# A change to a kernel

A Trainium2 kernel in raw Bass. Each change is traced through the code before it is run; then its result is given, and at the end why.

## The inputs

From the reference program:

~~~python
D_MODEL = 1024
BATCH = 1
SEQ = 256
DEPTH = 2
N_CONV_LAYERS = DEPTH // 2
N_MLA_LAYERS = DEPTH - N_CONV_LAYERS
CONV_WIDTH = 3
V_HEAD_DIM = 128
N_HEADS = D_MODEL // V_HEAD_DIM
QK_NOPE_DIM = 128
QK_ROPE_DIM = 64
KV_LORA_RANK = D_MODEL // 4
Q_LORA_RANK = 3 * D_MODEL // 8
D_FF = -(-8 * D_MODEL // (3 * 256)) * 256
ROPE_THETA = 10000.0
RMS_EPS = 1e-6
Q_BLOCK = 128
DEPTH_2 = 1
EPS = 1e-6
GRID_W = 64
D_MIX = D_MODEL
GLA_HEADS = 4
GLA_DK = 64
GLA_DV = 128
GLA_KEY_WIDTH = GLA_HEADS * GLA_DK
GLA_WIDTH = GLA_HEADS * GLA_DV
GLA_GATE_RANK = 16
GLA_GATE_NORM = 16.0
GLA_CHUNK = 64
ATT_HEADS = 8
ATT_KV_HEADS = 2
ATT_HEAD_DIM = 64
ATT_WIDTH = ATT_HEADS * ATT_HEAD_DIM
ATT_KV_WIDTH = ATT_KV_HEADS * ATT_HEAD_DIM
N_GROUPS = 8
EXPERTS_PER_GROUP = 8
N_EXPERTS = N_GROUPS * EXPERTS_PER_GROUP
TOP_K = 2
D_EXPERT = 512
MOE_BLOCK = 128
D_IN = 2336
_drawn_inputs = setup_inputs
def setup_inputs(seed=0):
    out = dict(first_inputs(seed))
    for name, value in second_inputs(seed + 1).items():
        if name != "x":
            out[name + "_2"] = value
    return out
def setup_inputs(seed=0):
    import zlib
    import numpy as np
    out = dict(_drawn_inputs(seed))
    spreads = {}
    factors = {'conv_ffn_norm_g': 3.571,
     'kv_norm_g': 6.471,
     'kv_latent_norm_g': 5.748,
     'mla_norm_g': 8.0,
     'mla_q_norm_g': 8.0,
     'mla_ffn_norm_g': 3.34,
     'gla_up_fwd_bias_2': 3.766,
     'gla_up_bwd_bias_2': 4.036,
     'gla_out_gain_2': 4.461,
     'q_norm_gain_2': 3.543,
     'k_norm_gain_2': 4.444,
     'att_out_gain_2': 4.831,
     'norm2_gain_2': 2.947,
     'b_group_2': 8.0,
     'b_expert_2': 7.219,
     'final_gain_2': 2.826}
    for name, (base, spread) in spreads.items():
        noise = np.random.default_rng([zlib.crc32(name.encode()), seed]).standard_normal(out[name].shape)
        drawn = base * np.exp(spread * noise) if base else spread * noise
        out[name] = __import__('jax').numpy.asarray(drawn.astype(out[name].dtype))
    for name, factor in factors.items():
        out[name] = (out[name] * factor).astype(out[name].dtype)
    return out
~~~

## The kernel

This version passes the check below. Parts that the changes do not touch are left out, as marked.

~~~python
import concourse.bass as bass
from concourse import mybir
import numpy as np
F32 = mybir.dt.float32
F32R = mybir.dt.float32r
I32 = mybir.dt.int32
U32 = mybir.dt.uint32
ALU = mybir.AluOpType
ACT = mybir.ActivationFunctionType
AX = mybir.AxisListType.X
P = 128
T = 256
TT = T // P
D = 1024
KD = D // P
EPS = 1e-6
# ... lines 17 to 27 left out
AH, AKV, AD = 8, 2, 64
# ... lines 29 to 31 left out
CAP = 32
QUAD = P // CAP
# ... lines 34 to 52 left out
ROWS = {}
_at = 0
N_FIRST = 32
# ... lines 56 to 69 left out
def shape_constants():
    c = np.zeros((P, NCONST), np.float32)
    def put(name, a):
        at, n = CONST[name]
# ... lines 74 to 86 left out
    for tt in range(TT):
        t = tt * P + p
        row, col = (t // 64).astype(np.float32), (t % 64).astype(np.float32)
        ang = np.concatenate([row[:, None] * inv, col[:, None] * inv], axis=1).astype(np.float32)
        at = CONST["ax_cos"][0] + 32 * tt
        c[:, at:at + 32] = np.cos(ang)
        at = CONST["ax_sin"][0] + 32 * tt
# ... lines 94 to 98 left out
def program(nc, a, consts_d, out):
    sems, chained = {}, {}
    def s(name):
        name = chained.get(name, name)
        if name not in sems:
            sems[name] = nc.alloc_semaphore(name)
        return sems[name]
    stages = {}
    for kind, runs in (
            ("acc", [(t, 2) for t in ("cv", "ffn1", "mla", "ffn2", "mix")]),
            ("ssq", [("cv", 2), ("ffn1", 2), ("mla", 2), ("latq", 1), ("latkv", 1), ("ffn2", 2), ("end1", 2), ("n1", 2), ("g", 1), ("a", 1),
                     ("n2", 2), ("end", 2)]),
            ("mean", [("cv", 2), ("ffn1", 1), ("mla", 1), ("latq", 1), ("latkv", 1), ("ffn2", 1), ("end1", 1), ("n1", 1), ("qkn", 1), ("g", 1),
                      ("a", 1), ("n2", 1), ("end", 2)]),
# ... lines 113 to 125 left out
    for sem, runs in (
            ("win_pe", [("logits", 1), ("aqT", 1), ("akT", 1), ("gscores", 1), ("kl_T", 1), ("kv", 1), ("own", 1), ("past", 1)]),
            ("win_dve", [("zt", 1), ("absx", 1), ("gqk_read", 1), ("d1d3", 1), ("qe_ke", 1), ("kl", 1), ("masked", 1), ("states", 1), ("osum", 1)]),
            ("win_act", [("qk_read", 1), ("gate_read", 1), ("softplus", 1), ("sg_read", 1), ("e", 4), ("gv_read", 1), ("klt", 1), ("past_read", 1)])):
# ... lines 130 to 133 left out
    def mark(name, n):
        sem, base = stages.get(name, (name, 0))
        return s(sem), base + n
# ... lines 137 to 148 left out
    at = nc.lookup_mloc(x_slots).addr
# ... lines 150 to 154 left out
    small = sb("small", [P, 256])
    WORK = 14336
    work = sb("work", [P, WORK])
    ps = nc.alloc_psum_tensor("ps", [P, 8, 512], F32)
    def const(name):
        at, n = CONST[name]
        return cst[:, at:at + n]
    ident = const("ident")
    def col(name, i=0):
        return pcol[:, ROWS[name] + i:ROWS[name] + i + 1]
    def wk(at, n):
        assert at + n <= WORK
        return work[:, at:at + n]
    def bank(b, n=512, at=0):
        return ps[:, b, at:at + n]
# ... lines 170 to 176 left out
    def split_hi(act, u, n, i=None):
# ... lines 178 to 181 left out
        act.activation(w_split[:, u % SPLIT, 0, 0:n], raw[:, u % RAW, 0:n], ACT.Copy).then_inc(s("hi_done"), 1)
# ... lines 183 to 188 left out
        at = slice(n * half, n * half + n)
# ... lines 190 to 201 left out
    def keep_busy(pe, n, b):
        for _ in range(n):
            pe.matmul(bank(b), zeros[:, :], zeros[:, None, :].broadcast_to([P, 4, P]), start=True, stop=True, skip_group_check=True)
# ... lines 205 to 217 left out
        for tt in tiles:
# ... lines 219 to 236 left out
        for tt in range(TT):
# ... lines 238 to 281 left out
    SQ = (2048, 8448)
    def square(act, tag, q, tt):
# ... lines 284 to 287 left out
        act.activation(wk(SQ[tag == "n2"], D), x, ACT.Square, accum_out=small[:, tt:tt + 1]).then_inc(s("all_ssq"), 1)
    def norm_act(act, tag, after):
        for tt in range(TT):
            act.wait_ge(*after(tt))
            square(act, tag, tt, tt)
    def tile_rstd_pool(pool, tag, q, tt):
        pool.wait_ge(*mark(f"{tag}_mean", q + 1))
        pool.tensor_tensor(small[:, 4 + tt:5 + tt], small[:, 2 + tt:3 + tt], const("half")[:, 0:1], ALU.pow).then_inc(s("all_rstd"), 1)
    def norm_pool(pool, tag):
        for tt in range(TT):
            tile_rstd_pool(pool, tag, tt, tt)
    def tile_rstd_dve(dve, tag, q, tt):
        dve.wait_ge(*mark(f"{tag}_ssq", q + 1))
        dve.tensor_scalar(small[:, 2 + tt:3 + tt], small[:, tt:tt + 1], 1.0 / D, EPS, ALU.mult, ALU.add).then_inc(s("all_mean"), 1)
        dve.wait_ge(*mark(f"{tag}_rstd", q + 1))
    def normed_rows(dve, tt):
        dve.tensor_scalar(wk(XN + tt * D, D), h[:, tt, :], small[:, 4 + tt:5 + tt], None, ALU.mult).then_inc(s("all_xn"), 1)
    def norm_dve(dve, tag):
        for tt in range(TT):
# ... lines 307 to 309 left out
        for tt in range(TT):
# ... lines 311 to 329 left out
    def add_sums(dve, units_done, prev, split=None):
        for q in range(3):
# ... lines 332 to 341 left out
            dve.tensor_tensor(h[:, tt, at:at + n], h[:, tt, at:at + n], src, ALU.add).then_inc(s("all_h"), 1)
    def both_rstd_dve(dve, tag):
        dve.wait_ge(*mark(f"{tag}_ssq", 2))
        dve.tensor_scalar(small[:, 2:4], small[:, 0:2], 1.0 / D, EPS, ALU.mult, ALU.add).then_inc(s("all_mean"), 1)
        dve.wait_ge(*mark(f"{tag}_rstd", 1))
    def both_rstd_pool(pool, tag, at=4):
        pool.wait_ge(*mark(f"{tag}_mean", 1))
        pool.tensor_tensor(small[:, at:at + 2], small[:, 2:4], const("half")[:, 0:1].broadcast_to([P, 2]), ALU.pow).then_inc(s("all_rstd"), 1)
# ... lines 350 to 352 left out
        for tt in range(TT):
# ... lines 354 to 357 left out
        for tt in range(TT):
# ... lines 359 to 392 left out
    def parameter_columns(pe, part, b):
# ... lines 394 to 398 left out
        pe.transpose(bank(b, n), work[0:n, ROW_AT + P * part:ROW_AT + P * part + P], ident[0:n, 0:n]).then_inc(s("pcol_T"), 1)
# ... lines 400 to 431 left out
        last = by_token(pe, u, ACC, (aT_hi[:, j % 2], aT_lo[:, j % 2]), [0, 1], 2, D, 512, False, j == JC - 1,
                        between=first_rows(pe, "cv", "ffn1") if j == JC - 1 else None)
        last.then_inc(s("used"), 1)
    def conv_act(act):
# ... lines 436 to 441 left out
        for j in range(JC):
# ... lines 443 to 452 left out
            act.activation(wk(CV, 512), bank(conv_bank(j, 0)), ACT.Copy).then_inc(s("cv_c"), 1)
# ... lines 454 to 525 left out
        prev, after = (("cv", "mla"), ("mla", "n1"))[n - 1]
# ... lines 527 to 616 left out
    def rstd_dve(dve, tag, groups, at, n):
# ... lines 618 to 620 left out
        last.then_inc(s("all_mean"), 1)
        dve.wait_ge(*mark(f"{tag}_rstd", 1))
    def rstd_pool(pool, tag, at, n):
        pool.wait_ge(*mark(f"{tag}_mean", 1))
        pool.tensor_tensor(small[:, at + n:at + 2 * n], small[:, at:at + n],
                           const("half")[:, 0:1].broadcast_to([P, n]), ALU.pow).then_inc(s("all_rstd"), 1)
# ... lines 627 to 632 left out
    SCALE = (NOPE + ROPE) ** -0.5
    cos_p = lambda tt: wk(ROT + 32 * tt, 32)
    sin_p = lambda tt: wk(ROT + 64 + 32 * tt, 32)
    def rope_tables_dve(dve):
# ... lines 637 to 640 left out
        for tt in range(TT):
# ... lines 642 to 652 left out
        dve.tensor_scalar(ang, ang, -1.0, float(np.pi / 2), ALU.mult, ALU.add).then_inc(s("angles"), 1)
# ... lines 654 to 668 left out
    def mla_pe(pe):
# ... lines 670 to 722 left out
        def rotated(half, b):
            pe.wait_ge(s("qpe"), half + 1)
# ... lines 725 to 759 left out
        def out_unit(q, tiles=range(TT)):
# ... lines 761 to 773 left out
        for tt in range(TT):
# ... lines 775 to 806 left out
    def mla_act(act):
# ... lines 808 to 813 left out
        def latent_squares(units, b, n, at):
# ... lines 815 to 818 left out
            last.then_inc(s("all_ssq"), 1)
# ... lines 820 to 828 left out
        def queries_read(unit, q, b):
            act.wait_ge(s("used"), unit + 1)
            act.activation(wk(QN + 512 * q, 512), bank(b), ACT.Copy).then_inc(s("qn_read"), 1)
        def keys_read(q, b):
            act.wait_ge(s("keys"), q + 1)
            act.activation(wk(KN + 1024 * q, 1024), ps[:, b:b + 2, :].rearrange("p b n -> p (b n)"), ACT.Copy).then_inc(s("kn_read"), 1)
        def rotated_read(half, b):
            act.wait_ge(s("qpe_T"), half + 1)
            act.activation(wk(QPT + 512 * half, 512), bank(b), ACT.Copy).then_inc(s("qpt"), 1)
        def head(t):
            if t < HEADS:
# ... lines 840 to 843 left out
                for tt, (c0, n) in enumerate(((0, P), (P, T))):
                    last = act.activation(wk(PB + 384 * (t % 2) + c0, n), wk(SM + 384 * (t % 2) + c0, n), ACT.Exp,
                                          bias=small[:, m + 2 + tt:m + 3 + tt], scale=SCALE, accum_out=small[:, m + 4 + tt:m + 5 + tt])
                last.then_inc(s("exps"), 1)
            if 1 <= t <= HEADS:
# ... lines 849 to 852 left out
                act.activation(wk(PT + 384 * (v % 2), 384), bank(2, 384), ACT.Copy).then_inc(s("pt_read"), 1)
            if t >= 2:
                v = t - 2
                act.wait_ge(s("att"), v + 1)
                act.activation(xT_hi[:, v, :], bank(3, T, T * (v % 2)), ACT.Copy).then_inc(s("at_hi"), 1)
# ... lines 858 to 861 left out
        act.activation(wk(KPT, T), bank(3, T), ACT.Copy).then_inc(s("kpt"), 1)
# ... lines 863 to 885 left out
    def mla_dve(dve):
# ... lines 887 to 895 left out
        for tt in range(TT):
# ... lines 897 to 904 left out
        for tt in range(TT):
# ... lines 906 to 910 left out
        for tt in range(TT):
# ... lines 912 to 924 left out
        def head(t):
            if t < HEADS:
# ... lines 927 to 931 left out
                dve.tensor_tensor(sm, bank(t % 2, 384), const("causal"), ALU.add).then_inc(s("sc_read"), 1)
# ... lines 933 to 973 left out
    def end1_dve(dve):
# ... lines 975 to 978 left out
        dve.tensor_scalar(small[:, 2:4], small[:, 0:2], 1.0 / D, EPS, ALU.mult, ALU.add).then_inc(s("all_mean"), 1)
        for tt in range(TT):
            dve.tensor_tensor(h[:, tt, :], h[:, tt, :], wk(GROW, D), ALU.mult).then_inc(s("gained"), 1)
# ... lines 982 to 985 left out
        dve.tensor_scalar(small[:, 22:24], small[:, 20:22], 1.0 / D, EPS, ALU.mult, ALU.add).then_inc(s("all_mean"), 1)
        for tt in range(TT):
# ... lines 988 to 991 left out
    def end1_act(act):
# ... lines 993 to 996 left out
        for tt in range(TT):
            act.wait_ge(s("gained"), tt + 1)
            act.activation(wk(D * tt, D), h[:, tt, :], ACT.Square, accum_out=small[:, 6 + tt:7 + tt]).then_inc(s("all_ssq"), 1)
    def end1_pool(pool):
        both_rstd_pool(pool, "end1")
        pool.wait_ge(*mark("n1_mean", 1))
        pool.tensor_tensor(small[:, 24:26], small[:, 22:24], const("half")[:, 0:1].broadcast_to([P, 2]), ALU.pow).then_inc(s("all_rstd"), 1)
    GQ, GK, GV, SG, ZT, QK, AV = 2048, 2560, 3072, 4096, 5120, 5632, 6912
    A = [0, 1024] + [7168 + 1024 * q for q in range(7)]
# ... lines 1006 to 1052 left out
        for tt in range(TT):
# ... lines 1054 to 1057 left out
    def gla_scores_pe(pe):
        pe.wait_ge(*mark("qe_ke", 1))
        pe.wait_ge(*mark("sg_read", 1))
        for d in range(2):
            for n in range(NCH):
                for r in range(2):
                    for par in range(2):
                        rows = slice(64 * par, 64 * par + 64)
                        at = 512 * d + T * r + CH * n
                        c = ((d * 2 + n // 2) * 2 + r) * CH
                        half = slice(64 * (n % 2), 64 * (n % 2) + 64)
# ... lines 1069 to 1079 left out
    def gla_kv_pe(pe):
        pe.wait_ge(*mark("klt", 1))
        for odd in (1, 0):
            if not odd:
                pe.wait_ge(*mark("masked", 1))
            for d, n in ((d, n) for d in range(2) for n in range(NCH) if n % 2 == odd and n != (NCH - 1, 0)[d]):
                rows = slice(64 * (n % 2), 64 * (n % 2) + 64)
# ... lines 1087 to 1097 left out
        for tt in range(TT):
# ... lines 1099 to 1103 left out
    def gla_past_pe(pe):
        for n in range(NCH):
            half = slice(64 * (n % 2), 64 * (n % 2) + 64)
            for r in range(2):
                for par in range(2):
                    rows = slice(64 * par, 64 * par + 64)
# ... lines 1110 to 1126 left out
    def win_act(act):
# ... lines 1128 to 1132 left out
        for tt in range(TT):
# ... lines 1134 to 1148 left out
        act_step(act, act.activation(blk(5), blk(3), ACT.Exp, scale=-1.0))
        act.activation(blk(3), blk(5), ACT.Ln, bias=1.0).then_inc(s("softplus"), 1)
# ... lines 1151 to 1153 left out
        for tt in range(TT):
# ... lines 1155 to 1158 left out
        act.activation(xw(QT, 1024), ps[:, 0:2, :].rearrange("p b n -> p (b n)"), ACT.Copy)
        act.wait_ge(*mark("akT", 1))
        act.activation(wk(KT, T), bank(2, T), ACT.Copy).then_inc(s("akt"), 1)
        act.wait_ge(*mark("d1d3", 1))
        act.activation(blk(4), blk(2), ACT.Exp).then_inc(s("e"), 1)
        act.activation(blk(6), blk(2), ACT.Exp, scale=-1.0).then_inc(s("e"), 1)
# ... lines 1165 to 1168 left out
        for tt in range(TT):
            last = act.activation(wk(GV + 512 * tt, 512), bank(4 + tt), ACT.Copy, scale=row_scale(tt))
# ... lines 1171 to 1173 left out
    def qk_squares_dve(dve):
        parts = [(A[5], 0, 1024), (A[6], 1024, 256)]
        dve.wait_ge(*mark("qk_read", 1))
        for at, first, n in parts:
# ... lines 1178 to 1180 left out
        for at, first, n in parts:
            last = dve.tensor_reduce(small[:, 88 + first // AD:88 + (first + n) // AD],
                                     wk(at, n).rearrange("p (g c) -> p g c", c=AD), AX, ALU.add)
        dve_step(dve, last)
        dve.tensor_scalar(small[:, 170:190], small[:, 88:108], 1.0 / AD, EPS, ALU.mult, ALU.add).then_inc(s("all_mean"), 1)
# ... lines 1186 to 1198 left out
    def qk_rope_pool(pool):
# ... lines 1200 to 1207 left out
        for tt in range(TT):
# ... lines 1209 to 1213 left out
        for tt in range(TT):
            pool.tensor_tensor(x[tt][:, :, :, 0], t[tt][0], t[tt][1], ALU.subtract)
            last = pool.tensor_tensor(x[tt][:, :, :, 1], t[tt][2], t[tt][3], ALU.add)
# ... lines 1217 to 1221 left out
    def win_dve(dve):
# ... lines 1223 to 1231 left out
        dve.tensor_tensor(work[0:16, ZT:ZT + 512].rearrange("p (z t) -> p z t", z=2), ps[0:16, 6, :].rearrange("p (z t) -> p z t", z=2),
# ... lines 1233 to 1240 left out
        dve.tensor_tensor(wk(GQ, 1024).rearrange("p (q t) -> p q t", q=4), ps[:, 2:4, :].rearrange("p b (q t) -> p (b q) t", q=2),
                          rb2(4), ALU.mult).then_inc(s("gqk_read"), 1)
        dve.wait_ge(*mark("softplus", 1))
        dve_step(dve, dve.scalar_tensor_tensor(blk(2), blk(3), -1.0 / 16, blk(4), ALU.mult, ALU.add))
        for g in range(2 * NCH):
            dve.tensor_tensor_scan(chunks(5, 0)[:, g, :], const("ones")[:, 0:CH], chunks(2, 0)[:, g, :], 0.0, ALU.mult, ALU.add)
            last = dve.tensor_tensor_scan(chunks(4, 1)[:, g, :], const("ones")[:, 0:CH], chunks(2, 1)[:, g, :], 0.0, ALU.mult, ALU.add)
        dve_step(dve, last)
        ahead_lo(dve, u + 5)
        for g in range(2 * NCH):
            last = dve.scalar_tensor_tensor(chunks(5, 1)[:, g, :], chunks(2, 1)[:, g, :], chunks(4, 1)[:, g, CH - 1:CH],
                                            chunks(4, 1)[:, g, :], ALU.add, ALU.subtract)
# ... lines 1253 to 1284 left out
    def gla_masked_dve(dve):
        dve.wait_ge(s("mask_room"), 1)
        dve.wait_ge(*mark("gscores", 1))
        for d in range(2):
            for half in range(2):
                rows = slice(64 * half, 64 * half + 64)
                at = CONST["keep_b" if d else "keep_f"][0]
                mask = cst[rows, at:at + 64].bitcast(U32)[:, None, :].broadcast_to([64, 4, 64])
                for par in range(2):
                    dst = work[rows, A[(3, 7)[d]]:A[(3, 7)[d]] + 1024].rearrange("p (g c) -> p g c", c=2 * P)[:, :, par * P + 64 * half:par * P + 64 * half + 64]
                    src = ps[rows, 6 + par, 256 * d:256 * d + 256].rearrange("p (g c) -> p g c", c=64)
                    last = dve.copy_predicated(dst, mask, src)
        last.then_inc(s("masked"), 1)
    def gla_states_dve(dve):
# ... lines 1299 to 1302 left out
        for q in range(3):
            for d in range(2):
                n = q + 1 if d == 0 else 2 - q
                m = n - 1 if d == 0 else n + 1
                for r in range(2):
# ... lines 1308 to 1310 left out
                    else:
                        prev = wk(A[(5, 8)[d]] + 256 * (m - 1 if d == 0 else m) + DV * r, DV)
                        at = A[2] + 512 * d + T * r + CH * m + LAST[d]
                        last = dve.scalar_tensor_tensor(dst, prev, work[:, at:at + 1], added(d, m, r), ALU.mult, ALU.add)
# ... lines 1315 to 1317 left out
    def gla_sum_dve(dve):
        dve.wait_ge(*mark("past_read", 1))
        dve.wait_ge(*mark("own", 1))
        for tt in range(TT):
            for par in range(2):
                o = lambda v: v.rearrange("p (r q c) -> p r q c", q=2, c=DV)[:, :, par, :]
                last = dve.tensor_tensor(o(wk(OSUM + 512 * tt, 512)), o(bank(4 + tt)),
                                         wk(A[0] + 512 * par + 256 * tt, 256).rearrange("p (r c) -> p r c", c=DV), ALU.add)
# ... lines 1326 to 1332 left out
    def gqa_pe(pe):
        pe.wait_ge(s("akt"), 1)
        for t in range(AH + 2):
            if t < AH:
                c, par = slot(t)
                rows = slice(64 * par, 64 * par + 64)
                if t >= 2:
                    pe.wait_ge(s("aexps"), t - 1)
                for tt in range(TT):
                    last = pe.matmul(bank(t % 2, T, T * tt), xw(QT, 1024)[rows, T * c + P * tt:T * c + P * tt + P],
                                     work[rows, KT:KT + T], start=True, stop=True, skip_group_check=True)
                last.then_inc(s("ascores"), 1)
            if t == 0:
                keep_busy(pe, 4, P_BANK)
                gla_scores_pe(pe)
            if 1 <= t <= AH:
# ... lines 1349 to 1351 left out
                keep_busy(pe, 4, P_BANK)
                pe.wait_ge(s("aexps"), v + 1)
                for kk in range(TT):
                    for tt in range(TT):
                        last = pe.transpose(bank(P_BANK, P, T * kk + P * tt), xw(PB2 + 512 * (v % 2) + T * tt + P * kk, P), ident)
                last.then_inc(s("aprobs_T"), 1)
            if t >= 2:
# ... lines 1359 to 1362 left out
                for tt in range(TT):
                    for kk in range(TT):
                        last = pe.matmul(bank(O_BANK, AD, T * tt + AD * (v % 4)), xw(PT2 + 512 * (v % 2) + T * kk + P * tt, P),
                                         wk(AV + P * kk + AD * (v // 4), AD), start=kk == 0, stop=kk == 1, skip_group_check=True)
# ... lines 1367 to 1376 left out
        def w_out(q):
            by_token(pe, U_WOUT + q, ACC, xT, [2 * q, 2 * q + 1], 2, D, 512, q == 0, q == 3,
# ... lines 1379 to 1383 left out
        for c in range(4):
            for tt in range(TT):
                last = pe.transpose(bank(ON_BANK + c // 2, P, (c % 2) * T + P * tt), xw(ON + 512 * tt + P * c, P), ident)
# ... lines 1387 to 1392 left out
    def gqa_act(act):
        for t in range(AH + 1):
            if t < AH:
# ... lines 1396 to 1399 left out
                for tt in range(TT):
                    last = act.activation(xw(PB2 + 512 * (t % 2) + T * tt, T), bank(t % 2, T, T * tt), ACT.Exp,
                                          bias=small[:, m + tt:m + tt + 1], scale=AD ** -0.5,
                                          accum_out=small[:, m + 2 + tt:m + 3 + tt])
                last.then_inc(s("aexps"), 1)
            if t >= 1:
# ... lines 1406 to 1409 left out
                act.activation(xw(PT2 + 512 * (v % 2), 512), bank(P_BANK), ACT.Copy).then_inc(s("apt_read"), 1)
            if t == 1:
                act.wait_ge(*mark("kl_T", 1))
                act.activation(blk(6), ps[:, 4:6, :].rearrange("p b n -> p (b n)"), ACT.Copy).then_inc(s("klt"), 1)
                ahead_hi(act, U_WIN + 8)
            if t == 3:
                act.wait_ge(*mark("past", 1))
                act.activation(blk(0), ps[:, 6:8, :].rearrange("p b n -> p (b n)"), ACT.Copy).then_inc(s("past_read"), 1)
            if t == 4:
                act.wait_ge(*mark("osum", 1))
                for q in range(8):
                    last = act.activation(wk(A[2] + P * q, P), wk(OSUM + P * q, P), ACT.Square, accum_out=small[:, 64 + q:65 + q])
                last.then_inc(s("all_ssq"), 1)
# ... lines 1423 to 1426 left out
        for tt in range(TT):
            last = act.activation(wk(A[2] + 512 * tt, 512), xw(OA + 512 * tt, 512), ACT.Square, accum_out=small[:, 164 + tt:165 + tt])
        last.then_inc(s("all_ssq"), 1)
        operand_act(act, "mo", "on_T", [(ON_BANK, 2), (ON_BANK + 1, 2)], lambda k: col("att_out", k), xT, first=4)
    def gqa_dve(dve):
        def weighted(half):
            dve.wait_ge(s("aatt"), 4 * half + 4)
            sums = small[:, 128 + 16 * half:144 + 16 * half].rearrange("p (h c) -> p h c", c=4)[:, :, 2:4]
            inv = small[:, 112 + 8 * half:120 + 8 * half].rearrange("p (h c) -> p h c", c=2)
            dve_step(dve, dve.reciprocal(inv, sums))
            for tt in range(TT):
                last = dve.tensor_tensor(xw(OA + 512 * tt + 256 * half, 256).rearrange("p (h c) -> p h c", c=AD),
# ... lines 1439 to 1441 left out
        for t in range(AH):
# ... lines 1443 to 1456 left out
            if t == 5:
                weighted(0)
                dve.wait_ge(*mark("g_ssq", 1))
                dve.tensor_scalar(small[:, 72:80], small[:, 64:72], 1.0 / DV, EPS, ALU.mult, ALU.add).then_inc(s("all_mean"), 1)
# ... lines 1461 to 1471 left out
        for tt in range(TT):
            last = dve.tensor_scalar(xw(ON + 512 * tt, 512), xw(OA + 512 * tt, 512), small[:, 168 + tt:169 + tt], None, ALU.mult)
        last.then_inc(s("on"), 1)
        operand_dve(dve, "mo", [(ON_BANK, 2), (ON_BANK + 1, 2)], lambda k: col("att_out", k), xT, first=4)
    XT2, XSTAT = 5120, 4096
    LG, EL, EM = 7168, 7328, 7456
    ONE = 7584
    AA, GATE, RANK, TMP = 7840, 7968, 8096, 8240
    TSEL = 7168
    GU, SI, AT, YS, ST = 8448, 8704, 8832, 9088, 9600
    N2 = 248
    BLK = D // QUAD
# ... lines 1484 to 1489 stand in the diff
            for k in range(KD):
                if tt == 0 and k % 2 == 0:
                    pe.wait_ge(s(("xt2_act", "xt2_dve")[k // 2 % 2]), k // 4 + 1)
# ... lines 1493 to 1499 stand in the diff
        pe.matmul(bank(RANK_BANK, NE, NE), const("ones"), a0, start=True, stop=False, skip_group_check=True)
# ... lines 1501 to 1508 stand in the diff
            act.wait_ge(*mark("n2_T", b + 1))
            for q in range(2):
                last = act.activation(wk(XT2 + 512 * b + T * q, T), bank(b, T, T * q), ACT.Copy, scale=col("norm2", 2 * b + q))
            last.then_inc(s("xt2_act"), 1)
        squares_act(act, "mix", "n2", 1)
        act.wait_ge(s("gmax"), 1)
        for tt in range(TT):
            m = 40 * tt
            act.activation(wk(TMP + 16 * tt, NG), wk(LG + 72 * tt, NG), ACT.Exp, bias=small[:, m + 8:m + 9],
                           accum_out=small[:, m + 9:m + 10]).then_inc(s("gsum"), 1)
        act.wait_ge(s("vdiff"), 1)
        for tt in range(TT):
            m = 40 * tt
            act.activation(small[:, m + 31:m + 32], small[:, m + 30:m + 31], ACT.Exp).then_inc(s("vexp"), 1)
    def router_dve(dve):
# ... lines 1524 to 1531 left out
        iota = const("iota")
        lg, el = wk(LG, 144).rearrange("p (t n) -> p t n", t=TT), wk(EL, 16)
        top = top_i[:, :].rearrange("p (t n) -> p t n", t=TT)
        tiles = range(TT)
# ... lines 1536 to 1541 left out
        each(lambda tt: dve.scalar_tensor_tensor(lg[:, tt, :], bank(4 + tt, NG + NE), small[:, N2 + tt:N2 + tt + 1], rowp[:, 128:200],
                                                 ALU.mult, ALU.add))
        each(lambda tt: dve.max(by_tile(0, 8)[:, tt, :], lg[:, tt, 0:NG]))
        dve.tensor_scalar(by_tile(8), by_tile(0), -1.0, None, ALU.mult).then_inc(s("gmax"), 1)
# ... lines 1546 to 1550 left out
        dve_step(dve, dve.tensor_reduce(el, wk(EM, 128).rearrange("p (j g) -> p j g", g=NG), AX, ALU.add))
# ... lines 1552 to 1554 left out
        dve_step(dve, dve.scalar_tensor_tensor(by_tile(28, 2), by_tile(24).broadcast_to([P, TT, 2]), float(EPG), by_tile(26, 2),
                                               ALU.mult, ALU.add))
# ... lines 1557 to 1562 left out
        dve.tensor_tensor(chosen.rearrange("p (t n) -> p t n", t=TT), ones[:, :, 0, :], ones[:, :, 1, :], ALU.add)\
# ... lines 1564 to 1567 left out
        dve_step(dve, dve.scalar_tensor_tensor(wk(EM, 128), bank(RANK_BANK, 128), 1.0, chosen, ALU.add, ALU.mult))
        dve_step(dve, dve.tensor_scalar(wk(RANK, 128), wk(EM, 128), -1.0, None, ALU.add))
    def by_tile(at, n=1):
        return small[:, 0:80].rearrange("p (t c) -> p t c", c=40)[:, :, at:at + n]
    def choices_dve(dve):
        dve.wait_ge(s("gsum"), 2)
        dve.wait_ge(s("vexp"), 2)
        dve_step(dve, dve.tensor_scalar(by_tile(32), by_tile(31), 1.0, None, ALU.add))
# ... lines 1576 to 1579 left out
        for tt in range(TT):
            last = dve.tensor_scalar(wk(GATE + NE * tt, NE), wk(ONE + 128 * tt, NE), by_tile(36)[:, tt, :], None, ALU.mult)
        dve_step(dve, last)
        for tt in range(TT):
            last = dve.scalar_tensor_tensor(wk(GATE + NE * tt, NE), wk(ONE + 128 * tt + NE, NE), by_tile(37)[:, tt, :],
                                            wk(GATE + NE * tt, NE), ALU.mult, ALU.add)
# ... lines 1586 to 1588 left out
        more = T // CAP - 1
# ... lines 1590 to 1592 left out
        dve_step(dve, dve.tensor_reduce(small[:, 140:141], small[:, 131:131 + more], AX, ALU.add))
        dve_step(dve, dve.tensor_scalar(small[:, 141:142], small[:, 140:141], 1.0, None, ALU.add))
        dve.tensor_copy(rounds_i[:, :], small[:, 141:142]).then_inc(s("rounds"), 1)
# ... lines 1596 to 1598 left out
    def rounds(eng, one_round):
        n = one_round(0)
        with eng.If(n > 1):
            with eng.Fori(1, n) as r:
                one_round(r)
        return n
    QUADS = NE // QUAD
# ... lines 1606 to 1614 left out
    assert LOOP_DOUBLES % SLOTS == 0 and LOOP % QUAD == 0 and LOOP // QUAD == 5
    assert LOOPS * LOOP + FIRST_STEP == NE - 2
    def expert_loop(eng, r, step):
        with eng.Fori(0, LOOPS) as i:
            for q in range(FIRST_STEP, FIRST_STEP + LOOP):
                step(i * LOOP + q, r * NE + i * LOOP + q, r * QUADS + i * (LOOP // QUAD) + q // QUAD, q, True, (r, i))
    def one_step(step, r, e, more):
        i = LOOPS if e >= FIRST_STEP else 0
        step(e, r * NE + e, r * QUADS + e // QUAD, e - i * LOOP, more, (r, i))
# ... lines 1624 to 1636 left out
        at = RAW + 2 * ((U_WOUT + 1 + k - 6) % SPLIT)
# ... lines 1638 to 1647 left out
    def moe_sp(sp):
# ... lines 1649 to 1660 left out
        def one_round(r):
            if not isinstance(r, int):
                sp.wait_ge(s("combined"), r + 1)
# ... lines 1664 to 1677 left out
            for half, sem in ((0, landed(DOUBLES - 1)), (1, s("moe_last"))):
                sp.dma_start(slot_of(DOUBLES - 1)[:, half, :], a["moe_units"][DOUBLES - 1, :, UNIT * half:UNIT * half + UNIT]).then_inc(sem, 16)
            if isinstance(r, int):
                sp.wait_ge(s("rounds"), 1)
                return round_count(sp)
        rounds(sp, one_round)
    def moe_pe(pe):
        pe.sem_inc(s("combined"), 1)
# ... lines 1686 to 1691 left out
        def up_like(at, d, b, x, lane, half):
            w = double(at, d).rearrange("p u (k s c) -> p (u k) s c", k=2, s=2)
            for k in range(4):
                for j in range(QUAD):
                    last = pe.matmul(ps[CAP * j:CAP * j + CAP, b, 0:BLK], x[:, 4 * half + k, CAP * lane:CAP * lane + CAP],
                                     w[:, k, j // 2, BLK * (j % 2):BLK * (j % 2) + BLK], start=half == k == 0, stop=half == 1 and k == 3,
                                     skip_group_check=True)
            last.then_inc(s("moe_read"), 1)
        def down_part(w, ks, b, par):
            for k in ks:
                for j in range(QUAD):
                    last = pe.matmul(ps[CAP * j:CAP * j + CAP, b, 0:BLK], astat[par][:, k % 2, k // 2, :], w[:, k, BLK * j:BLK * j + BLK],
                                     start=k == 0, stop=k == 3, skip_group_check=True)
# ... lines 1705 to 1708 left out
        def gather(quad, half, b):
            if half == 0:
                pe.wait_ge(s("sel"), quad + 1)
            for k in range(4 * half, 4 * half + 4):
                for tt in range(TT):
                    last = pe.matmul(bank(b, P, (k % 4) * P), h[:, tt, P * k:P * k + P], sel[:, tt, :],
                                     start=tt == 0, stop=tt == 1, skip_group_check=True)
            last.then_inc(s(("x_first", "x_second")[half]), 1)
        def turn(E, par, b):
            pe.wait_ge(s("gu_read"), E + 1)
            pe.wait_ge(s("tsel"), E + 1)
            for c in range(2):
                pe.transpose(bank(b, P, P * c), wk(GU + P * c, P), ident)
            for tt in range(TT):
# ... lines 1723 to 1733 stand in the diff
        def step(e, E, quad, q, more, at):
            d, par, lane = 3 * q - 1, q % 2, q % QUAD
            x = x_buffer(q // QUAD)
            if lane == 0:
                pe.wait_ge(s("xa"), quad + 1)
            up_like(at, d, par, x, lane, 0)
            pe.wait_ge(s("y_out"), E)
            turn(E - 1, 1 - par, T_BANK)
            if q >= FIRST_STEP:
# ... lines 1743 to 1752 left out
        def one_round(r):
# ... lines 1754 to 1763 left out
            if isinstance(r, int):
                pe.wait_ge(s("rounds"), 1)
# ... lines 1766 to 1769 left out
            x = x_buffer(q // QUAD)
            up_like(at, d, 1, x, QUAD - 1, 0)
# ... lines 1772 to 1774 left out
            up_like(at, d + 1, 1, x, QUAD - 1, 1)
# ... lines 1776 to 1788 left out
        rounds(pe, one_round)
    def moe_act(act):
        act.activation(small[:, 250:251], cst[:, 0:1], ACT.Silu)
        act.sem_inc(s("y_out"), 1)
        def x_half(quad, buf):
            act.wait_ge(s("x_first"), quad + 1)
            for k in range(4):
                last = act.activation(buf[:, k, :], bank(X_BANK, P, P * k), ACT.Copy, scale=col("norm2", k))
            last.then_inc(s("xa"), 1)
        def gu_out(at, d, par):
            act.wait_ge(s("moe_read"), doubles_before(at, d + 2))
            act.activation(wk(GU, BLK), bank(par, BLK), ACT.Copy).then_inc(s("gu_read"), 1)
        def turned(E, par, b):
            act.wait_ge(s("gu_T"), E + 1)
            act.activation(wk(ST + 256 * par, 256), bank(b, 256, 256), ACT.Copy)
            act.activation(wk(SI, 128).rearrange("p (c j m) -> p c j m", c=2, j=2),
                           bank(b, 256).rearrange("p (c s j m) -> p c s j m", c=2, s=2, j=2)[:, :, 0, :, :], ACT.Silu).then_inc(s("si"), 1)
        def y_out(at, d, par, b):
            act.wait_ge(s("moe_read"), doubles_before(at, d + 1))
            act.activation(wk(YS + BLK * par, BLK), bank(b, BLK), ACT.Copy).then_inc(s("y_out"), 1)
        def step(e, E, quad, q, more, at):
            d, par, lane = 3 * q - 1, q % 2, q % QUAD
            turned(E - 1, 1 - par, T_BANK)
            gu_out(at, d, par)
            if more and lane == 2:
                x_half(quad + 1, x_buffer(q // QUAD + 1))
            y_out(at, d + 2, 1 - par, T_BANK)
        def one_round(r):
            g = r * NE
            x_half(r * QUADS, xstat[0])
            gu_out((r, 0), 0, 0)
            one_step(step, r, 1, True)
            expert_loop(act, r, step)
            n = None
            if isinstance(r, int):
                act.wait_ge(s("rounds"), 1)
                n = round_count(act)
            one_step(step, r, NE - 2, False)
            at, q = (r, LOOPS), NE - 1 - LOOPS * LOOP
            d = 3 * q - 1
            turned(g + (NE - 2), 0, T_BANK)
            gu_out(at, d, 1)
            turned(g + (NE - 1), 1, X_BANK)
# ... lines 1832 to 1838 stand in the diff
            if isinstance(e, int):
                return wk(at + NE * tt + e, n)
            return work[:, bass.ds(e + (at + NE * tt), n)]
        def select(e, quad):
            for tt in range(TT):
                for one in range(QUAD):
                    last = dve.tensor_scalar(sel[:, tt, CAP * one:CAP * one + CAP], const("iota")[:, 0:CAP], column(RANK, e + one, tt),
                                             small[:, N2 + tt:N2 + tt + 1], ALU.is_equal, ALU.mult)
            last.then_inc(s("sel"), 1)
        def places(e, par):
            for tt in range(TT):
                last = dve.tensor_scalar(wk(TSEL + 256 * par + P * tt, P).rearrange("p (j m) -> p j m", j=QUAD),
                                         const("iota")[:, None, 0:CAP].broadcast_to([P, QUAD, CAP]), column(RANK, e, tt), column(GATE, e, tt),
# ... lines 1852 to 1861 left out
        def step(e, E, quad, q, more, at):
            par, lane = q % 2, q % QUAD
# ... lines 1864 to 1867 left out
            if more and lane == 3:
                x_half(quad + 1, x_buffer(q // QUAD + 1), X_BANK)
        def one_round(r):
# ... lines 1871 to 1876 left out
            one_step(step, r, 1, True)
            expert_loop(dve, r, step)
            n = None
            if isinstance(r, int):
                dve.wait_ge(s("rounds"), 1)
                n = round_count(dve)
            one_step(step, r, NE - 2, False)
            a_mul(g + (NE - 2), 0, T_BANK)
            places(NE - 1, 1)
            a_mul(g + (NE - 1), 1, X_BANK)
# ... lines 1887 to 1906 stand in the diff
    rowp = sb("rowp", [P, 2 * AD + NG + NE])
    pos_i = sb("pos_i", [P, TT], I32)
    top_i = sb("top_i", [P, 32], U32)
    frow_at = nc.lookup_mloc(rb).addr
    spare = sb("spare", [P, (frow_at + 4 * D - nc.lookup_mloc(top_i).addr - 128) // 4])
    frow = nc.alloc_sbuf_tensor_at("frow", [P, D], F32, offset=frow_at)
    with nc.Block() as block:
        def load_rows(eng, names):
            for name, src in names:
                v = a[src]
                v = v.rearrange({1: "(k p) -> k p", 2: "a (k p) -> (a k) p", 3: "a b (k p) -> (a b k) p"}[len(v.shape)], p=P)
                first = names is FIRST_ROWS
                row = ROWS[name] - (0 if first else N_FIRST)
                at = ROW_AT + (0 if first else P)
                eng.dma_start(work[row:row + v.shape[0], at:at + P], v).then_inc(s("first_params" if first else "params"), 16)
# ... lines 1922 to 1951 left out
        def _(pool):
            pool.wait_ge(s("consts_loaded"), 16)
            pool.memset(zeros[:, :].bitcast(F32), 0.0).then_inc(s("zeros"), 1)
            norm_pool(pool, "cv")
# ... lines 1956 to 1970 left out
            pool.wait_ge(*mark("mla_h", 3))
            pool.dma_start(wk(GROW, D), a["final_norm_g"][None, :].broadcast_to([P, D])).then_inc(s("grow"), 16)
            rope_tabs_pool(pool)
            end1_pool(pool)
            qk_rope_pool(pool)
            rstd_pool(pool, "qkn", 170, 20)
            qk_scaled_pool(pool)
            mask_room_pool(pool)
            rstd_pool(pool, "g", 72, 8)
            rstd_pool(pool, "a", 166, 2)
# ... lines 1981 to 1987 stand in the diff
            conv_act(act)
            ffn_act(act, 1, U_FFN1, "cv", lambda k: col("ffn1_norm", k))
            mla_act(act)
            ffn_act(act, 2, U_FFN2, "mla", lambda k: col("ffn2_norm", k))
# ... lines 1992 to 1999 stand in the diff
            ffn_dve(dve, 1, U_FFN1, lambda k: col("ffn1_norm", k), "cv")
            mla_dve(dve)
            ffn_dve(dve, 2, U_FFN2, lambda k: col("ffn2_norm", k), "mla")
# ... lines 2003 to 2009 stand in the diff
            parameter_columns(pe, 0, 7)
            conv_pe(pe)
            ffn_pe(pe, 1, U_FFN1)
            mla_pe(pe)
            ffn_pe(pe, 2, U_FFN2)
            win_pe(pe)
            router_pe(pe)
            moe_pe(pe)
def columns(w, starts, width):
    return np.stack([w[:, c:c + width].reshape(-1, P, width).transpose(1, 0, 2).reshape(P, -1) for c in starts])
def rows(w, starts, height):
# ... lines 2021 to 2023 left out
def packed_weights(v):
# ... lines 2025 to 2027 left out
    out["conv_units"] = in_turn(*(columns(w, [kind * D + c for c in every(D, 256)], 256) for kind in range(3)),
                                rows(v["conv_w_out"][0], every(D, 256), 256))
    for n, name in ((1, "conv_ffn"), (2, "mla_ffn")):
        w = v[name + "_w13"][0]
        out[f"ffn{n}_units"] = in_turn(*(columns(w, [kind * DFF + c for c in every(DFF, 256)], 256) for kind in range(2)),
                                       rows(v[name + "_w2"][0], every(DFF, 256), 256))
    out["dq_units"] = rows(v["mla_w_dq"][0], every(D, 512), 512)
    out["dkv_units"] = rows(v["w_dkv"], every(D, 512), 512)
    out["uq_units"] = columns(v["mla_w_uq"][0], every(1536, 384), 384)
    out["ukv_units"] = columns(v["w_ukv"], every(2048, 1024), 1024)
    out["wo_units"] = rows(v["mla_w_o"][0], every(D, 256), 256)
# ... lines 2039 to 2041 left out
    out["wout_units"] = rows(v["w_out_2"][0], every(D, 256), 256)
    up = np.stack([v[name][0].reshape(NE, 4, 2, P, DE).transpose(0, 1, 3, 2, 4) for name in ("w_gate_2", "w_up_2")], axis=4)
    up = up.reshape(NE, 2, 2, P, UNIT).transpose(0, 1, 3, 2, 4).reshape(NE, 2, P, 2 * UNIT)
    down = v["w_down_2"][0].reshape(NE, 4, P, D).transpose(0, 2, 1, 3).reshape(NE, P, 2 * UNIT)
# ... lines 2046 to 2058 left out
def kernel(**inputs):
# ... lines 2060 to 2071 left out
    out = nc.dram_tensor("out_0", (1, T, D), F32, kind="ExternalOutput").ap()
# ... lines 2073 to 2075 left out
~~~

## The check

Each version is built for the chip and then run in the instruction-level simulator with its race detector on. The run must end, and the outputs must be finite and agree with the reference within bounds. A version can fail by a data race, a semaphore race, a deadlock, NaN or inf, wrong values, a read of memory that it has not written, or a refusal by the build. The simulator fills memory that was never written with NaN and refuses most reads of bytes that still belong to an earlier tile. The race detector takes semaphore waits and drains, with what follows from them, as order. Queue order serves between TensorE's matmuls and transposes, except in the row-tile case below; on another engine it does not order a compute instruction's write after an earlier compute instruction's read, whatever the distance. It also counts as data races, when nothing orders them, two engines on one PSUM bank and 32-partition quadrant, reads included; two matmuls from different row tiles of one tiling mode into one bank and quadrant; and two Pool instructions in which different Q7 cores both read or both write the same 16 partitions, the cores being counted from each operand's start partition. A wait on an engine's compute instruction covers its earlier compute instructions. Most reads of SBUF or PSUM bytes last written under another tensor's name are refused, padding included.

## Change 1, to the kernel above

~~~diff
--- before.py
+++ after.py
@@ -1484,6 +1484,13 @@
     xstat = [wk(XSTAT + 1024 * b, 1024).rearrange("p (k m) -> p k m", m=P) for b in range(3)]
     astat = [wk(AT + 128 * b, 128).rearrange("p (c j m) -> p c j m", c=2, m=CAP) for b in range(2)]
     RANK_BANK, COUNT_BANK = 3, 2
+    def sums(tt):
+        return ps[:, 4 + 2 * tt:6 + 2 * tt, :].rearrange("p b n -> p (b n)")
+    def sums_part(tt, j):
+        return bank(4 + 2 * tt + j // 2, BLK, BLK * (j % 2))
+    def residual(pe, tt):
+        for j in range(QUAD):
+            pe.matmul(sums_part(tt, j), ident, h[:, tt, BLK * j:BLK * j + BLK], start=True, stop=True, skip_group_check=True)
     def router_pe(pe):
         other_rows(pe, "mix", "n2")
         for tt in range(TT):
@@ -1493,7 +1500,10 @@
                 last = pe.matmul(bank(4 + tt, NG + NE), wk(XT2 + T * k + P * tt, P), wr[:, k, :], start=k == 0, stop=k == KD - 1,
                                  skip_group_check=True)
         last.then_inc(s("rlogits"), 1)
-        keep_busy(pe, 16, 7)
+        residual(pe, 1)
+        pe.wait_ge(s("gmax"), 1)
+        residual(pe, 0)
+        keep_busy(pe, 4, 1)
         pe.wait_ge(s("choices"), 1)
         a0, a1 = wk(AA, NE), wk(AA + NE, NE)
         pe.matmul(bank(RANK_BANK, NE), const("before"), a0, start=True, stop=True, skip_group_check=True)
@@ -1501,8 +1511,7 @@
         pe.matmul(bank(RANK_BANK, NE, NE), const("before"), a1, start=False, stop=True, skip_group_check=True).then_inc(s("ranks"), 1)
         pe.matmul(bank(COUNT_BANK, NE), const("ones"), a0, start=True, stop=False, skip_group_check=True)
         pe.matmul(bank(COUNT_BANK, NE), const("ones"), a1, start=False, stop=True, skip_group_check=True).then_inc(s("ranks"), 1)
-        for b in range(4, 8):
-            keep_busy(pe, 1, b)
+        keep_busy(pe, 4, 1)
     def router_act(act):
         squares_act(act, "mix", "n2", 0)
         for b in (0, 2):
@@ -1723,11 +1732,12 @@
                 last = pe.transpose(bank(b, P, 2 * P + P * tt), wk(TSEL + 256 * par + P * tt, P), ident)
             last.then_inc(s("gu_T"), 1)
         def combine(par, final=False):
-            for tt in range(TT):
-                for j in range(QUAD):
+            for turned in range(TT):
+                for j in (0, 1, 2, 3):
+                    tt = (j + turned) % 2
                     rows = slice(CAP * j, CAP * j + CAP)
                     at = ST + 256 * par + P * tt
-                    last = pe.matmul(bank(4 + j, BLK, BLK * tt), work[rows, at:at + P], work[rows, YS + BLK * par:YS + BLK * par + BLK],
+                    last = pe.matmul(sums_part(tt, j), work[rows, at:at + P], work[rows, YS + BLK * par:YS + BLK * par + BLK],
                                      start=False, stop=True, skip_group_check=True)
             if final:
                 last.then_inc(s("combined"), 1)
@@ -1832,7 +1842,7 @@
             y_out(at, d + 2, 0, T_BANK)
             y_out(at, d + 3, 1, 0)
             return n
-        rounds(act, one_round)
+        return rounds(act, one_round)
     def moe_dve(dve):
         gain2 = pcol[:, ROWS["norm2"] + 4:ROWS["norm2"] + 8]
         def column(at, e, tt, n=1):
@@ -1887,20 +1897,23 @@
             dve.tensor_scalar(wk(RANK, 2 * NE), wk(RANK, 2 * NE), -float(CAP), None, ALU.add).then_inc(s("next_ranks"), 1)
             dve.wait_ge(s("next_ranks"), r + 1)
             return n
-        return rounds(dve, one_round)
-    def end_dve(dve, n):
-        dve.wait_ge(s("combined"), n + 1)
-        for tt in range(TT):
-            acc = ps[:, 4:8, BLK * tt:BLK * tt + BLK]
-            row = h[:, tt, :].rearrange("p (b c) -> p b c", b=QUAD)
-            dve.tensor_tensor(row, row, acc, ALU.add).then_inc(s("summed"), 1)
+        rounds(dve, one_round)
+    def end_act(act, n):
+        act.wait_ge(s("combined"), n + 1)
+        for tt in range(TT):
+            act.activation(wk(SQ[0], D), sums(tt), ACT.Square, scale=1.0 / 32, accum_out=small[:, tt:tt + 1]).then_inc(s("all_ssq"), 1)
+            act.wait_ge(*mark("end_ssq", tt + 1))
+            act.activation(small[:, 2 + tt:3 + tt], small[:, tt:tt + 1], ACT.Copy, bias=EPS).then_inc(s("all_mean"), 1)
+    def end_pool(pool):
+        for tt in range(TT):
+            pool.wait_ge(*mark("end_mean", tt + 1))
+            pool.tensor_tensor(small[:, 4 + tt:5 + tt], small[:, 2 + tt:3 + tt], const("half")[:, 0:1], ALU.pow).then_inc(s("all_rstd"), 1)
+    def end_dve(dve):
         dve.wait_ge(s("rows_loaded"), 16)
         for tt in range(TT):
-            tile_rstd_dve(dve, "end", tt, tt)
-            dve.scalar_tensor_tensor(h[:, tt, :], h[:, tt, :], small[:, 4 + tt:5 + tt], frow[:, :], ALU.mult, ALU.mult)\
+            dve.wait_ge(*mark("end_rstd", tt + 1))
+            dve.scalar_tensor_tensor(h[:, tt, :], sums(tt), small[:, 4 + tt:5 + tt], frow[:, :], ALU.mult, ALU.mult)\
                 .then_inc(s("result"), 1)
-    def end_act(act):
-        norm_act(act, "end", lambda tt: (s("summed"), tt + 1))
     rounds_i = sb("rounds_i", [P, 1], I32)
     rb = sb("rb", [P, T])
     up = sb("up", [16, 2, 256])
@@ -1981,7 +1994,7 @@
             both_rstd_pool(pool, "n2", N2)
             pool.wait_ge(s("choices"), 1)
             pool.dma_start(frow[:, :], a["final_gain_2"][None, :].broadcast_to([P, D])).then_inc(s("rows_loaded"), 16)
-            norm_pool(pool, "end")
+            end_pool(pool)
         @block.scalar
         def _(act):
             load_rows(act, FIRST_ROWS)
@@ -1992,8 +2005,7 @@
             end1_act(act)
             win_act(act)
             router_act(act)
-            moe_act(act)
-            end_act(act)
+            end_act(act, moe_act(act))
         @block.vector
         def _(dve):
             conv_dve(dve)
@@ -2003,7 +2015,8 @@
             end1_dve(dve)
             win_dve(dve)
             router_dve(dve)
-            end_dve(dve, moe_dve(dve))
+            moe_dve(dve)
+            end_dve(dve)
         @block.tensor
         def _(pe):
             pe.wait_ge(s("consts_loaded"), 16)
~~~

### Trace

1. The hunks, in order.
   - New helpers: `sums(tt)` is banks 4+2tt and 5+2tt. `sums_part(tt, j)` is a 256-column half of bank 4+2tt+j//2. `residual` writes ident times h there with `start=True`.
   - `router_pe`: the bank 7 filler becomes `residual(pe, 1)`, a `gmax` wait, `residual(pe, 0)` and filler on bank 1. The zeroing matmuls on banks 4 to 7 become filler on bank 1.
   - `combine`: new loop order, output `sums_part(tt, j)` instead of `bank(4 + j, BLK, BLK * tt)`.
   - `moe_act` returns the round count; `moe_dve` no longer does.
   - The tail: the square reads PSUM on ScalarE, the mean moves to ScalarE, the pow goes to `end_pool`, and the final product on VectorE reads `sums(tt)`. The semaphore `summed` goes away.
   - The three engine blocks call the new functions.

2. Do the residual writes meet readers of their banks? The logits use `bank(4 + tt, NG + NE)`, so banks 4 and 5. `residual(pe, 1)` writes banks 6 and 7, which the logits do not touch. `residual(pe, 0)` writes banks 4 and 5 after `pe.wait_ge(s("gmax"), 1)`. The `gmax` increment sits on a VectorE instruction that follows the `scalar_tensor_tensor` reads of banks 4 and 5, and a wait covers earlier instructions of that engine. That closes banks 4 and 5. The last readers of bank 6 before the router are in left-out lines, as is the body of `other_rows`; nothing is concluded there.

3. Filler on bank 1: bank 1 held transposes read by ScalarE before `xt2_act`, and `router_pe` waits on `xt2_act` and `xt2_dve` up to k//4 + 1 = 2 before the last logits. The copy of bank 1 for b=0/2 lies partly in left-out VectorE lines, but those waits cover both engines. Ranks use bank 3 and counts bank 2. No collision shows.

4. Written bits in `residual`, BLK = 1024/4 = 256. For tt=0:
   - j=0 writes bank 4 columns 0 to 255 with `start=True`: bits cleared over the bank, then set on 0 to 255.
   - j=1 writes bank 4 columns 256 to 511, again `start=True`. The Trainium skill's PSUM page says such a matmul clears bits over the whole 2 KiB bank in the quadrants it writes. Bits on 0 to 255 are now clear, the data stays.
   - j=2 and j=3 do the same in bank 5; tt=1 likewise in banks 6 and 7.
   
   Does anything set those bits again before `combine`? The following `keep_busy(pe, 4, 1)` calls touch only bank 1, and the ranks banks 3 and 2. The removed loop `for b in range(4, 8): keep_busy(pe, 1, b)` was the full-width write that set all 512 columns.

5. First `combine` then: for j=0, tt=0 it writes bank 4 columns 0 to 255 with `start=False`. Bits clear, so it overwrites, and h[:, 0, 0:256] is gone from the sum. Blocks j=1 and j=3 have bits set and add correctly. Blocks 0 and 2 of both token tiles lose the residual stream. Later experts accumulate on the rest. That gives finite wrong values, certain on every schedule.

6. Row tiles in `combine`. Operands are `work[rows, ...]` with rows 32j to 32j+31, so K=32 and j is the row tile; the output covers all 128 partitions. By hand:
   - turned=0: j=0 → tt 0, bank 4; j=1 → tt 1, bank 6; j=2 → tt 0, bank 5; j=3 → tt 1, bank 7.
   - turned=1: j=0 → tt 1, bank 6; j=1 → tt 0, bank 4; j=2 → tt 1, bank 7; j=3 → tt 0, bank 5.
   
   Bank 6 is written by row tile 1 (second matmul), then by row tile 0 (fifth). Bank 4 is written by row tile 0 (first), then row tile 1 (sixth). Banks 5 and 7 pair row tiles 2 and 3. All four quadrants are shared.

7. Does something order those pairs? The loop has no wait, and the only increment is on the last matmul when `final`. The columns are disjoint, but the PSUM page makes bank and quadrant the unit: two TensorE writes from different row tiles of one tiling mode raise the collision. Queue order is not accepted across row tiles. Does the alternation of tt help? The fifth matmul queues behind row tile 0's own first, but the tensor engine page has different row tiles starting about 4 ns apart, so the second matmul can still be streaming. The former `bank(4 + j, ...)` gave each row tile its own bank; this one does not. The finding stands for every expert, starting with the first `combine`.

8. The tail. ScalarE waits `combined` n+1, with n from its own `rounds`; the final inc is on the last matmul, which does not by itself repair step 7. Square with scale 1/32 yields x²/1024, summed is the mean; then Copy with immediate bias EPS after `end_ssq` tt+1 covers the same-engine dependency. Pool waits `end_mean` and touches only SBUF. VectorE waits `end_rstd` tt+1, which follows ScalarE's read of banks 4+2tt, 5+2tt. While VectorE reads banks 4 and 5, ScalarE reads 6 and 7: different banks. The VectorE product has one PSUM tensor input and writes h in SBUF, whose `gather` reads precede `combined`. Stage counts ("end", 2) match two increments each. These close.

9. Weighing. Two faults are certain: unordered matmuls of different row tiles into one bank and quadrant in the first `combine`, and residual blocks 0 and 2 overwritten because of cleared bits. The bank conflict is met while the simulation runs with the race detector on; the wrong values only show in the final comparison. The forecast is a data race first, with wrong values behind it.

Verdict before the run: it fails with a data race (chance of passing: 3 in 100).

### Result

The version failed with a data race.

~~~text
PsumBankConflict: PSUM bank conflict (core 0): PE WRITE(ps) and the earlier PE WRITE(ps) both use PSUM bank 6, partitions 0-31, and nothing orders them: the earlier instruction is PE instruction #4913 and engine PE is only synchronized with PE instructions through #4891. PSUM collision: two Tensor Engine matmuls from different row tiles (stationary operands at SBUF partitions 32 and 0, tiling mode 32x128) write the same PSUM bank quadrant (partitions 0-127 and 0-127) without ordering. The PE array runs different row tiles of one tiling mode concurrently; on trn2 this is NRT error 1004 (PSUM_COLLISION) at 4 or more fp32 columns per matmul and silently wrong sums at 1-2 columns.
Prior Instruction I-7972 :  PE Matmult out=[dt.float32@ps_set+3328:[[4096, 128], [1, 256]]] in=[dt.float32@work_set+467840:[[14336, 32], [1, 256]], dt.float32@work_set+468480:[[14336, 32], [1, 128]]] start_tensor_calc=False stop_tensor_calc=True tile_size=(32, 128) tile_position=(32, 0) 
Current Instruction I-7975 :  PE Matmult out=[dt.float32@ps_set+3072:[[4096, 128], [1, 256]]] in=[dt.float32@work_set+9088:[[14336, 32], [1, 256]], dt.float32@work_set+9728:[[14336, 32], [1, 128]]] start_tensor_calc=False stop_tensor_calc=True tile_size=(32, 128) tile_position=(0, 0) 
~~~

## Trying a fix

Step 7 found it: the second and fifth matmuls of `combine`, at SBUF partitions 32 and 0, are the two writes to bank 6. `sums_part` must give each row tile its own bank. The cleared bits of steps 4 and 5 need mending too.

~~~diff
--- before.py
+++ after.py
@@ -1486,10 +1486,11 @@
     RANK_BANK, COUNT_BANK = 3, 2
     def sums(tt):
-        return ps[:, 4 + 2 * tt:6 + 2 * tt, :].rearrange("p b n -> p (b n)")
+        return ps[:, 4:8, BLK * tt:BLK * tt + BLK]
     def sums_part(tt, j):
-        return bank(4 + 2 * tt + j // 2, BLK, BLK * (j % 2))
-    def residual(pe, tt):
-        for j in range(QUAD):
-            pe.matmul(sums_part(tt, j), ident, h[:, tt, BLK * j:BLK * j + BLK], start=True, stop=True, skip_group_check=True)
+        return bank(4 + j, BLK, BLK * tt)
+    def residual(pe, pair):
+        for j in (2 * pair, 2 * pair + 1):
+            for tt in range(TT):
+                pe.matmul(sums_part(tt, j), ident, h[:, tt, BLK * j:BLK * j + BLK], start=tt == 0, stop=True, skip_group_check=True)
     def router_pe(pe):
         other_rows(pe, "mix", "n2")
@@ -1902,5 +1903,6 @@
         act.wait_ge(s("combined"), n + 1)
         for tt in range(TT):
-            act.activation(wk(SQ[0], D), sums(tt), ACT.Square, scale=1.0 / 32, accum_out=small[:, tt:tt + 1]).then_inc(s("all_ssq"), 1)
+            act.activation(wk(SQ[0], D).rearrange("p (b c) -> p b c", b=QUAD), sums(tt), ACT.Square, scale=1.0 / 32,
+                           accum_out=small[:, tt:tt + 1]).then_inc(s("all_ssq"), 1)
             act.wait_ge(*mark("end_ssq", tt + 1))
             act.activation(small[:, 2 + tt:3 + tt], small[:, tt:tt + 1], ACT.Copy, bias=EPS).then_inc(s("all_mean"), 1)
@@ -1911,7 +1913,9 @@
     def end_dve(dve):
         dve.wait_ge(s("rows_loaded"), 16)
+        dve.wait_ge(*mark("end_ssq", 2))
         for tt in range(TT):
             dve.wait_ge(*mark("end_rstd", tt + 1))
-            dve.scalar_tensor_tensor(h[:, tt, :], sums(tt), small[:, 4 + tt:5 + tt], frow[:, :], ALU.mult, ALU.mult)\
+            dve.scalar_tensor_tensor(h[:, tt, :].rearrange("p (b c) -> p b c", b=QUAD), sums(tt), small[:, 4 + tt:5 + tt],
+                                     frow[:, :].rearrange("p (b c) -> p b c", b=QUAD), ALU.mult, ALU.mult)\
                 .then_inc(s("result"), 1)
     rounds_i = sb("rounds_i", [P, 1], I32)
~~~

Row tile j now writes only bank 4 + j. `residual(pe, 1)` still touches banks 6 and 7 before `gmax`; the second matmul of each bank meets clear bits, overwrites and sets them. Both token tiles now share all four banks, so VectorE waits for both squares. The remaining risk is the three-dimensional square with `accum_out`, whose sum must span all four blocks, and a hidden fault in left-out lines. A pass is more likely than not. Chance of passing: 80 in 100.

The patched version passed the check.

The run confirms that the patched lines close the bank conflict and that the square over three dimensions sums all four blocks within the check's bounds; the patched version was not run on a chip. The patch cures the fault. It gives up the two-bank `sums(tt)`, and with it the overlap of VectorE's first product with ScalarE's second square. Neither the `start=tt == 0` hunk nor the added `end_ssq` wait was tested alone.

## Why change 1 failed

The rule that decides the case is on the Trainium skill's PSUM page and in the message: different row tiles of one tiling mode may not write one bank and quadrant unordered, and disjoint columns do not help. Before the change, `bank(4 + j, BLK, BLK * tt)` gave each row tile its own bank, so queue order was enough.

A chip can be harmed too, where the two matmuls overlap in time: they have 256 columns, and the skill page gives error 1004 at four or more.

The trace in hindsight. The forecast was right: steps 6 and 7 decided it. Step 3 has a false detail: it lets ScalarE read the transposes in bank 1, but the printed loop `for b in (0, 2):` has ScalarE read only banks 0 and 2, so the copy of bank 1 likely lies in the left-out VectorE lines. Step 5's lost residual follows from the printed lines but was never shown by a run, since the race came first. The patched version does not have it: with `start=tt == 0` the tt=0 matmul clears each bank once, and the tt=1 matmul overwrites where bits are clear and sets them. Steps 2 and 3 rest partly on left-out lines, for earlier readers of bank 6 and for the VectorE copies. Step 8's stage counts are printed for `ssq` and `mean`, not for `rstd`. The first result bears out step 7's answer that alternating tt does not order the row tiles.

To carry over. When a change moves accumulator addresses of matmuls whose operands start at different 32-partition rows, list bank and quadrant against row tile for one full pass and, among matmuls of one tiling mode, require one row tile per bank and quadrant, or a wait or an explicit drain between them. Here every output covers all four quadrants, so that means one row tile per bank. Where `start=True` matmuls fill parts of one bank, check which bits the last one leaves set.
